# A change to a kernel

A Trainium2 kernel in raw Bass. Each change is traced through the code before it is run; then its result is given, and at the end why.

## The inputs

From the reference program:

~~~python
D_MODEL = 1024
BATCH = 1
SEQ = 512
DEPTH = 1
NSA_HEADS = 8
NSA_KV_GROUPS = 2
NSA_HEAD_DIM = 64
CMP_LEN = 32
CMP_STRIDE = 16
CMP_HIDDEN = 128
SLC_LEN = 64
N_SELECT = 16
WINDOW = 512
Q_BLOCK = 128
FORCE_SCORE = 1e4
HGRN_HEADS = 4
HGRN_KEY_DIM = 128
HGRN_VAL_DIM = 128
HGRN_CHUNK = 64
D_FF = -(-8 * D_MODEL // (3 * 256)) * 256
RMS_EPS = 1e-6
NSA_WIDTH = NSA_HEADS * NSA_HEAD_DIM
NSA_KV_WIDTH = NSA_KV_GROUPS * NSA_HEAD_DIM
HGRN_KEY_WIDTH = HGRN_HEADS * HGRN_KEY_DIM
HGRN_VAL_WIDTH = HGRN_HEADS * HGRN_VAL_DIM
MIX_WIDTH = NSA_WIDTH + HGRN_VAL_WIDTH
IN_SIZES = (NSA_WIDTH,) + (NSA_KV_WIDTH,) * 6 + (3 * NSA_HEADS, HGRN_KEY_WIDTH, HGRN_KEY_WIDTH, HGRN_VAL_WIDTH, HGRN_VAL_WIDTH)
IN_WIDTH = sum(IN_SIZES)
DEPTH_2 = 2
CHUNK = 64
EPS = 1e-6
ROPE_THETA = 10000.0
SB_HEAD_DIM = 64
SB_WIDTH = D_MODEL // 2
SB_HEADS = SB_WIDTH // SB_HEAD_DIM
DF_HEAD_DIM = 64
DF_WIDTH = D_MODEL - SB_WIDTH
DF_HEADS = DF_WIDTH // (2 * DF_HEAD_DIM)
D_FF_2 = 4 * D_MODEL
def setup_inputs(seed=0):
    out = dict(first_inputs(seed))
    for name, value in second_inputs(seed + 1).items():
        if name != "x":
            out[name + "_2"] = value
    return out
def setup_inputs(seed=0):
    import zlib
    import numpy as np
    out = dict(_drawn_inputs(seed))
    spreads = {}
    factors = {'norm_mix': 3.627,
     'q_norm': 8.0,
     'k_norm': 8.0,
     'hgrn_o_norm': 6.555,
     'norm_ffn': 3.841,
     'attn_norm_2': 5.419,
     'subln_norm_2': 64.0,
     'lam_q2_2': 29.674,
     'mlp_norm_2': 11.608,
     'final_norm_2': 8.019,
     'lam_q1_2': 4.921,
     'lam_k1_2': 5.487}
    for name, (base, spread) in spreads.items():
        noise = np.random.default_rng([zlib.crc32(name.encode()), seed]).standard_normal(out[name].shape)
        drawn = base * np.exp(spread * noise) if base else spread * noise
        out[name] = jnp.asarray(drawn.astype(out[name].dtype))
    for name, factor in factors.items():
        out[name] = (out[name] * factor).astype(out[name].dtype)
    return out
~~~

## The kernel

This version passes the check below. Parts that the changes do not touch are left out, as marked.

~~~python
import math
from contextlib import ExitStack
import numpy as np
import concourse.bass as bass
from concourse import mybir
F32 = mybir.dt.float32
F32R = mybir.dt.float32r
BF16 = mybir.dt.bfloat16
I32 = mybir.dt.int32
ALU = mybir.AluOpType
ACT = mybir.ActivationFunctionType
AX = mybir.AxisListType
# ... lines 13 to 15 left out
SV = 0.0
POOL_PART = 3
WIDTH, MB, FINE = 1, 2, 0
EARLY = 0
PICK = 3
SE = "G"
LIM = 3
AHEAD = 3
# ... lines 24 to 29 stand in the diff
        self.q = {e: [] for e in "PAVGS"}
        self.n = {}
# ... lines 32 to 37 stand in the diff
        t = 0.0
        for w in waits:
            if isinstance(w, list):
                t = max(t, self.when(w))
            elif w is not None:
                t = max(t, self.done[w] + PS_ if w[0] == "P" else self.due(w, "P"))
        return t
    def wait(self, e, waits):
        for w in waits:
            if w is None:
                continue
            if isinstance(w, list):
                self.wait(e, w)
                continue
            s, v = w
            self.clock[e] = max(self.clock[e], self.due(w, e))
# ... lines 54 to 56 left out
    def put(self, e, make, waits, sem=None, by=1, ns=100.0):
        self.wait(e, waits)
        if sem:
            self.clock["D"] = max(self.clock["D"], self.clock[e]) + ns
            end = self.clock["D"] + 2000.0
        else:
            self.clock[e] += ns
            end = self.clock[e]
# ... lines 65 to 70 left out
    def play(self, e, eng, sems):
        for s, v, make in self.q[e]:
            if make is None:
                eng.wait_ge(sems[s], v)
            elif v:
# ... lines 76 to 78 left out
class Pool:
    def __init__(self, bufs, *tickets):
        self.free = [(b, list(tickets)) for b in bufs]
    def grab(self):
        while not self.free:
            yield None
        return self.free.pop(min(range(len(self.free)), key=lambda i: self.q.when(self.free[i][1])) if PICK & 1 else 0)
    def grab_soon(self):
        while True:
# ... lines 88 to 94 stand in the diff
        self.free.append((b, list(tickets)))
class Turns:
    def __init__(self, q):
        self.q = q
        self.parts = []
    def spawn(self, gen):
        self.parts.append(gen)
        self.fresh = True
    def refuse(self, main):
        raise ValueError("no part can go on")
    def step(self, gen, times):
# ... lines 106 to 112 left out
        return r is not None
    def run(self, main):
        alive = True
# ... lines 116 to 133 stand in the diff
def decoder_program(nc, x_d, norm_mix, w_in, q_norm, k_norm, cmp_pos_k, cmp_pos_v, cmp_k_w1, cmp_k_w2,
                    cmp_v_w1, cmp_v_w2, lb_logits, hgrn_o_norm, w_out, norm_ffn, w_gate_up, w_down,
                    w_in_2, w_o_2, attn_norm_2, subln_norm_2, lam_q1, lam_k1, lam_q2, lam_k2, mlp_norm_2,
                    w_ff1_2, w_ff2_2, final_norm_2, rope_d, out_d):
    Q = Queues()
    Pool.q = Q
    TR = Turns(Q)
# ... lines 141 to 153 left out
    NR, NS = 4, 4
# ... lines 155 to 168 left out
    nsm = r.t("nsm", [128, 56])
    gate = r.t("gate", [128, 4, 24])
    gbc = Region(G0, HT0).t("gbc", [128, 1024])
# ... lines 172 to 180 left out
    htmp_ = [r.t("htmp%d" % i, [128, 1024]) for i in range(2)]
# ... lines 182 to 251 left out
    ps = [es.enter_context(nc.psum_tensor("ps%d" % i, [128, 512], F32)) for i in range(8)]
# ... lines 253 to 257 left out
    def mm(out, l, rr, st, sp, *w, sig=False):
        n = size(rr)
        ns = 2 * max(107.0, 0.833 * n) if l.dtype == F32 else max(107.0 if l.dtype == F32R else 56.0, 0.42 * n)
        return Q.put("P", lambda e: e.matmul(out, l, rr, start=st, stop=sp, skip_group_check=True), w, by=int(sig), ns=ns)
    def tr(out, in_, idn, *w, sig=False):
        return Q.put("P", lambda e: e.transpose(out, in_, idn), w, by=int(sig), ns=109.0 if in_.dtype == F32 else 56.0)
    def A(out, in_, func, *w, bias=None, scale=None, acc=None):
        kw = {}
        if bias is not None:
            kw["bias"] = bias
        if scale is not None:
            kw["scale"] = scale
        if acc is not None:
            kw["accum_out"] = acc
        return Q.put("A", lambda e: e.activation(out, in_, func, **kw), w, ns=53.0 + 0.83 * size(in_) + 95.0 * ("bias" in kw) + 95.0 * ("accum_out" in kw))
    def copyA(out, in_, *w):
        return A(out, in_, ACT.Copy, *w)
    def copyV(out, in_, *w, ns=None):
        return Q.put("V", lambda e: e.tensor_copy(out, in_), w, ns=ns or 70.0 + 1.04 * size(in_))
    def tt(eng, out, a, b, op, *w):
        ns = 70.0 + 1.04 * size(out) if eng == "V" else 300.0 + 165.0 * size(out) if op == ALU.pow else 150.0 + (1.66 if "broadcast" in str(op) else 2.1) * size(out)
        return Q.put(eng, lambda e: e.tensor_tensor(out, a, b, op), w, ns=ns)
    def ts(eng, out, a, s1, s2, op0, op1, *w):
        ns = 70.0 + 0.7 * size(out) if eng == "V" else 100.0 + size(out)
        if op1 is None:
            return Q.put(eng, lambda e: e.tensor_scalar(out, a, s1, s2, op0), w, ns=ns)
        return Q.put(eng, lambda e: e.tensor_scalar(out, a, s1, s2, op0, op1), w, ns=ns)
    def stt(out, a, s, b, op0, op1, *w):
        return Q.put("V", lambda e: e.scalar_tensor_tensor(out, a, s, b, op0, op1), w, ns=100.0 + 1.1 * size(out))
    def red(out, a, op, *w, negate=False):
        return Q.put("V", lambda e: e.tensor_reduce(out, a, AX.X, op, negate=negate), w, ns=70.0 + 1.04 * size(a))
    def recip(out, a, *w):
        return Q.put("V", lambda e: e.reciprocal(out, a), w, ns=120.0)
    def pick(out, mask, data, *w):
        return Q.put("V", lambda e: e.copy_predicated(out, mask, data), w, ns=70.0 + 1.04 * size(out))
    def scan(out, a, zero, *w):
        return Q.put("V", lambda e: e.tensor_tensor_scan(out, a, zero, 1.0, ALU.mult, ALU.add), w, ns=70.0 + 1.04 * size(out))
    def fill(eng, out, v, *w):
        return Q.put(eng, lambda e: e.memset(out, v), w, ns=140.0)
    def dma(out, in_, sem, *w, eng="S"):
        return Q.put(eng, lambda e: e.dma_start(out, in_), w, sem=sem, by=16, ns=20.0 + size(out) * 128 * 4 / 360.0)
    def select(out, in_, pattern, base, cm, fillv, *w):
        return Q.put("G", lambda e: e.affine_select(out=out, in_=in_, compare_op=ALU.is_ge, fill=fillv, base=base,
# ... lines 301 to 308 left out
    def rsqrt(out, ss, inv_n, *w):
        n = out.shape[1]
        p = out.shape[0]
        a = ts("G", out, ss, inv_n, EPS, ALU.mult, ALU.add, *w)
        return tt("G", out, out, cst[0:p, 0:1].to_broadcast([p, n]), ALU.pow, a, cst_ready)
    ld = []
    x_ready = []
    def cload(dst, src):
        ld.append(dma(dst, src, "c"))
# ... lines 318 to 330 left out
                o += c
            plan.append((2, n, pieces))
    def rows(w, nk):
# ... lines 334 to 339 stand in the diff
        freed = 0
        arrived = {}
        raw_free = [None] * NR
        sp_free = [None] * NS
        ready = [None] * NS
    W = Weights
    def load_next():
        i = W.loaded
        if i >= len(plan):
            return
        W.loaded += 1
        nk, n, pieces = plan[i]
        dst = raw[i % NR][:, 0:nk * n].rearrange("p (k n) -> p k n", k=nk)
        for o, c, src in pieces:
            W.arrived[i] = dma(dst[:, :, o:o + c], src, "raw%d" % (i % NR), W.raw_free[i % NR])
    def split_next():
        i = W.split
        if i >= len(plan):
            return
        while W.loaded <= i:
            load_next()
        W.split += 1
        s, nk, n = i % NS, plan[i][0], plan[i][1]
# ... lines 363 to 369 stand in the diff
        W.raw_free[i % NR] = b
        W.ready[s] = b
        load_next()
    def take_unit():
        i = W.used
        assert i < W.freed + NS
        while W.split <= i:
            split_next()
        W.used += 1
        return i % NS, W.ready[i % NS]
    def free_unit(t):
        W.sp_free[W.freed % NS] = t
        W.freed += 1
    def split_ahead():
        while W.split < min(W.freed + NS, len(plan)):
# ... lines 385 to 387 left out
    main_banks = Pool([0, 1, 2, 3])
    side_banks = Pool([4, 5, 6, 7])
    htmp = Pool(htmp_)
    ncell = [0]
    def nt(key, t, pool, xw, gw, hp=None):
        hp = hp or htmp
        h, hw = yield from hp.grab()
        c = nsm[:, ncell[0]:ncell[0] + 1]
        ncell[0] += 1
        yield from soon(xw, hw, slack=SV)
        a = A(h[:, :], x[:, t, :], ACT.Square, xw, hw, acc=c)
        rt = rsqrt(c, c, 1.0 / 1024, a)
        yield from soon(rt, gw, slack=SV)
        b = [stt(h[:, c0:c0 + 512], x[:, t, c0:c0 + 512], c, gbc[:, c0:c0 + 512], ALU.mult, ALU.mult, rt, gw, a) for c0 in (0, 512)]
        norm_read[t] = b[1]
        yield from transposed(key, t, pool, [h[:, 128 * k:128 * k + 128] for k in range(8)], b, lambda tk: hp.give(h, tk))
    def transposed(key, t, pool, srcs, sw, done):
        outs = []
        for half in range(2):
# ... lines 407 to 410 left out
            yield from soon(tk, slack=SV)
# ... lines 412 to 417 left out
            outs.append(a2)
        done(tk)
        hT_ready[(key, t)] = outs
    def mixed_pair(key, t, j, srcs, sw, hfree):
        yield from soon(sw)
        b, bw = yield from side_banks.grab_soon()
# ... lines 424 to 426 left out
        yield from soon(tk, slack=SV)
        src = ps[b][:, 0:256].rearrange("p (k n) -> p k n", k=2)
        hi = hTh[:, 2 * j:2 * j + 2, 128 * t:128 * t + 128]
        lo = hTl[:, 2 * j:2 * j + 2, 128 * t:128 * t + 128]
        a1 = copyA(hi, src, tk, hfree)
        a2 = tt("V", lo, src, f32(hi), ALU.subtract, a1, hfree)
# ... lines 433 to 441 stand in the diff
        return d[k]
    def passes(ks):
        return [(k, a, b) for k in ks for a, b in ((0, 0), (0, 1), (1, 0))]
# ... lines 445 to 451 stand in the diff
        if kind == "tok":
            fws = [128] * 4
        banks = [None] * len(fws)
        units = []
        def chunk(i, j, part, t0, t1):
            while len(units) <= j:
# ... lines 458 to 464 stand in the diff
                    if kind == "tok":
                        o = ps[b][:, 0:n]
                        l = hs[a][:, kt, 128 * i:128 * i + 128]
                        rr = ws[c][s][:, kk * n:kk * n + n]
                    else:
                        o = ps[b][0:fws[i], t0:t1]
                        l = ws[a][s][:, kk * n + 128 * i:kk * n + 128 * i + fws[i]]
                        rr = hs[c][:, kt, t0:t1]
                    end = kk == 1 and (a, c) == (1, 0)
                    tk = mm(o, l, rr, j == 0 and kk == 0 and (a, c) == (0, 0) and part == 0, j == 3 and end, rdy, bw, sig=end)
                if kk == 0:
                    split_ahead()
                    if FINE:
                        yield 1.0
            last[0] = tk
        last = [None]
        if halves:
            for part in range(2):
                yield from ready_for_unit(key, (2 * part, 2 * part + 1), None)
                for i in range(4):
                    if part == 0:
                        banks[i] = yield from main_banks.grab()
                for j in range(4):
                    for i in range(4):
                        yield from chunk(i, j, part, 256 * part, 256 * part + 256)
# ... lines 490 to 492 left out
                    if part == 1:
                        free_unit(last[0])
        else:
            for i0 in range(0, len(fws), width):
                here = range(i0, min(i0 + width, len(fws)))
                for j in range(4):
                    for i in here:
                        yield from ready_for_unit(key, [i] if kind == "tok" else range(4), order[j] if order else None)
                        if j == 0:
                            banks[i] = yield from main_banks.grab()
                        yield from chunk(i, j, 0, 0, 512)
                        yield 1.0
                        if i == len(fws) - 1:
                            free_unit(last[0])
# ... lines 507 to 510 left out
        tk = last[0]
# ... lines 512 to 523 left out
        split[k] = ((h, l), b)
    def first_usplits():
        split.clear()
        us.free = [(b, list(phase_w)) for b in us_]
# ... lines 528 to 544 stand in the diff
                            k == 0 and (a, c) == (0, 0), k == nk - 1 and (a, c) == (1, 0), rdy, ur, banks[b][1],
                            sig=(a, c) == (1, 0))
            split_ahead()
            return tk
        for k in range(nk - tail):
            units.append(take_unit())
            if k + 2 < nk:
# ... lines 552 to 558 stand in the diff
            units.append(take_unit())
# ... lines 560 to 578 stand in the diff
        def evac_for(gi):
            hold = {}
            def evac(i, b, tk):
                phase()
                if i < 2:
                    s, sw = yield from gtmp.grab()
                    a = A(s[:, :], ps[b][:, :], ACT.Silu, tk, sw)
                    main_banks.give(b, a)
                    hold[i] = (s, a)
                else:
# ... lines 589 to 591 left out
                    main_banks.give(b, a)
# ... lines 593 to 595 left out
        for gi in range(11):
            if gi == 10:
                TR.spawn(first_usplits())
            yield from group(key, "feat", 512, evac_for(gi), halves=(gi == 0), fws=[128] * 4)
    def up_relu2(key):
        def evac_for(gi):
            def evac(i, b, tk):
                phase()
                s, sw = yield from gtmp.grab()
                a = A(s[:, :], ps[b][:, :], ACT.Relu, tk, sw)
                main_banks.give(b, a)
# ... lines 607 to 611 left out
        for gi in range(8):
            if gi == 7:
                TR.spawn(first_usplits())
            yield from group(key, "feat", 512, evac_for(gi), halves=(gi == 0), fws=[128] * 4)
    phase_w = []
    def phase():
        if not phase_w:
            phase_w[:] = fence()
            gtmp.free = [(b, list(phase_w)) for b in gtmp_]
            htmp.free = [(b, list(phase_w)) for b in htmp_]
    def attend(items, ptp):
        done = [{}, {}, {}, {}]
        held = [0]
        def stage(n, f):
            for i, it in enumerate(items):
                if n:
                    yield from need(done[n - 1], i)
                elif AHEAD:
# ... lines 630 to 635 left out
        def grab():
            while held[0] >= LIM:
# ... lines 638 to 641 left out
        def give(b, *w):
            held[0] -= 1
            side_banks.give(b, *w)
        for it in items:
# ... lines 646 to 651 left out
    def transpose_item(it, ptp):
# ... lines 653 to 655 left out
        b, bw = yield from side_banks.grab_soon()
        yield from soon(bw)
        for j, (ap, w) in enumerate(bufs):
            tk = tr(ps[b][:, 128 * j:128 * j + 128], ap, ident[:, :], w, bw, sig=(j == nb - 1))
        it["p_done"](tk)
        yield from soon(tk, slack=SV)
# ... lines 662 to 666 left out
    def pv_item(it, ptp):
# ... lines 668 to 674 left out
        for j, (v, vw, c0, dv) in enumerate(it["v"]):
# ... lines 676 to 680 left out
        if o["left"] == 0:
            yield from soon(tk, slack=SV)
            yield from o["final"](b, tk)
    def split_item(it, ptp):
        blocks, m = it["blocks"], it["split"]
        it["pt"] = []
        for i in range(0, len(blocks), 4):
# ... lines 688 to 692 left out
            for j, (ap, w) in enumerate(part):
# ... lines 694 to 696 left out
            yield from soon(tk, slack=SV)
# ... lines 698 to 701 left out
    def pv_split(it, ptp):
# ... lines 703 to 708 left out
        for (hi, lo), rdy, n in it["pt"]:
            yield from soon(rdy, o["bw"])
            for e in range(0, n, n1):
                v, vw = it["v"](k)
                k += 1
                mm(ps[b][:, c0:c0 + n1], v, hi[0:m, e:e + n1], o["left"] == o["count"], False, rdy, vw, o["bw"])
# ... lines 715 to 718 left out
        if o["left"] == 0:
            yield from soon(tk, slack=SV)
# ... lines 721 to 724 left out
    def logits(b, bw, qi, heads, mask, qk, w):
# ... lines 726 to 729 left out
        for j, h in enumerate(heads):
# ... lines 731 to 759 left out
    def constants():
# ... lines 761 to 764 left out
        a = A(cst[:, 16:24], cst[:, 16:24], ACT.Exp, b0, b1)
        b = tt("V", l1, l0, l1, ALU.add, a)
        a = recip(l1, l1, b)
        a = tt("V", cst[:, 4:8], l0, l1, ALU.mult, a)
        lb_ready.append(ts("V", cst[:, 8:12], cst[:, 4:8], -1.0, 1.0, ALU.mult, ALU.add, a))
# ... lines 770 to 785 left out
    def mixer1():
# ... lines 787 to 800 left out
        def prep_q(t, s, a):
# ... lines 802 to 806 left out
            rt = rsqrt(c, c, 1.0 / 64, b)
# ... lines 808 to 815 left out
            outs = []
# ... lines 817 to 837 left out
        def prep_kv(t, s, a, vt):
# ... lines 839 to 844 left out
            rt = rsqrt(c, c, 1.0 / 64, b)
# ... lines 846 to 857 left out
            outs = []
# ... lines 859 to 871 left out
        def ev_cg(i, b, tk):
            if i < 2:
                z = cz[i]
                src = ps[b][:, :].rearrange("p (j r) -> p r j", r=2)
                ws = []
# ... lines 877 to 900 left out
        def compress():
# ... lines 902 to 943 left out
            rt = rsqrt(c, c, 1.0 / 64, o)
# ... lines 945 to 958 left out
            ws = []
# ... lines 960 to 989 left out
        def softmax_weights(it):
            qi, heads, N, br, g = it["qi"], it["heads"], 128 * (it["qi"] + 1), it["br"], it["g"]
            nh = len(heads)
            zc, bufs, P = cell(nh), [], []
# ... lines 994 to 1055 left out
        def fin_group(qi, g):
            def fin(b, tk):
                p, pw = yield from sq.grab()
                a = copyA(p[0:64, :], ps[b][64:128, :], tk, pw)
                ws = []
# ... lines 1061 to 1087 left out
        def ev_act(dst, ready):
            def evac(i, b, tk):
# ... lines 1090 to 1092 left out
                if i == 3:
                    TR.spawn(sig_f() if dst is hf else sig_q())
# ... lines 1095 to 1098 left out
        def sig_f():
            a = A(hf[:, :, :], hf[:, :, :], ACT.Sigmoid, *[hf_ready[i] for i in range(4)])
            yield 1.0
            for h in range(4):
                f_done[h] = ts("V", hf[:, h, :], hf[:, h, :], cst[:, 8 + h:9 + h], cst[:, 4 + h:5 + h], ALU.mult, ALU.add, a, lb_ready)
            yield 1.0
        def sig_q():
            for h in range(4):
                j, jw = yield from sq.grab()
                a = A(j[:, :], hq[:, h, :], ACT.Sigmoid, hq_ready[h], jw)
# ... lines 1109 to 1112 left out
        def ev_hi(t, b, tk):
            yield from need(lam_ready, 1)
            a = copyV(hv[:, t, :], ps[b][:, :], tk, lam_ready)
            main_banks.give(b, a)
            hv_ready[t] = a
        def ev_hg(t, b, tk):
            a = copyA(mixR1[:, t, :], ps[b][:, :], tk, lam_ready)
            main_banks.give(b, a)
# ... lines 1121 to 1126 left out
        def sig_g():
            for t in range(4):
                j, jw = yield from sq.grab()
                a = A(j[:, :], mixR1[:, t, :], ACT.Sigmoid, hg_raw[t], jw)
# ... lines 1131 to 1135 left out
        def hgrn():
# ... lines 1137 to 1139 left out
            def factors(s, lv):
                h = s["h"]
                f, q_ = hf[:, h, :], hq[:, h, :]
                if lv < 0:
                    yield from need(f_done, h)
                    yield from need(qq_done, h)
                    s["kk"] = ts("V", hk[:, :], f, -1.0, 1.0, ALU.mult, ALU.add, f_done[h], free["hk"])
# ... lines 1147 to 1163 left out
                halves = lambda ap: ap.rearrange("p (b s m) -> p b s m", s=2, m=m)
                qc, qw = yield from qcs.grab()
                s["qm"] = tt("V", qc[:, :].rearrange("p (b m) -> p b m", m=m), halves(q_)[:, :, 1, :], halves(f)[:, :, 1, :], ALU.mult,
# ... lines 1167 to 1169 left out
                else:
                    lhs, kw = yield from kbs.grab()
                    s["km"] = tt("G", halves(lhs[:, :])[:, :, 0, :], halves(hk[:, :])[:, :, 0, :], halves(hB[:, :])[:, :, 0, :], ALU.mult,
# ... lines 1173 to 1177 left out
            def products(s, lv):
# ... lines 1179 to 1182 left out
                yield from soon([s["kk"], qq_done[h]] if lv < 0 else s["at"] if lv == 9 else list(s[lv][2:4]))
# ... lines 1184 to 1190 left out
                elif lv == 9:
                    for t in range(4):
# ... lines 1193 to 1199 left out
                        for j, (l, i) in enumerate(lst):
                            tk = mm(ps[b][:, 128 * t:128 * t + 128], l, hv[:, i, 128 * h:128 * h + 128], t == 0 and j == 0, t == 3 and j == len(lst) - 1,
                                    s["at"], bw, [hv_ready[i] for i in range(4)], sig=(t == 3 and j == len(lst) - 1))
# ... lines 1203 to 1219 left out
            def taken(s, lv):
                b, tk = s[("b", lv)]
                yield from soon(tk, slack=SV)
                if lv < 0:
                    s["at"] = [tt("V", AT[:, :, :], ps[b][:, :].rearrange("p (t n) -> p t n", t=4), ident[:, :].unsqueeze(1).to_broadcast([128, 4, 128]),
                                  ALU.mult, tk, free["AT"])]
                elif lv < 7:
# ... lines 1227 to 1230 left out
                    s["at"] = [pick(dst, msk.unsqueeze(1).to_broadcast([128, 4, 64 // m, m]), src, tk, s["at"], lm_ready)]
                elif lv == 7:
                    s["at"].append(copyA(AO1[:, :], ps[b][:, 0:256], tk, free["AT"]))
                elif lv == 8:
                    s["at"].append(copyA(AO2[:, :, :], ps[b][:, :].rearrange("p (t n) -> p t n", t=2), tk, free["AT"]))
# ... lines 1236 to 1238 left out
                side_banks.give(b, s["at"][-1])
            def finish(h, b, tk):
# ... lines 1241 to 1244 left out
                a = A(j[:, :], ps[b][:, :], ACT.Square, tk, jw)
                a = red(c, j[:, :].rearrange("p (t e) -> p t e", t=4), ALU.add, a)
                rt = rsqrt(c, c, 1.0 / 128, a)
                yield from soon(rt, slack=SV)
                a = tt("V", j[:, :].rearrange("p (t e) -> p t e", t=4), ps[b][:, :].rearrange("p (t e) -> p t e", t=4),
                       c.unsqueeze(2).to_broadcast([128, 4, 128]), ALU.mult, rt, a)
# ... lines 1251 to 1255 left out
                if h == 3:
                    hgrn_done.append(fence())
                    for t in range(4):
                        x_ready[t] = dma(x[:, t, :], x_d[0, t * 128:(t + 1) * 128, :], "x%d" % t, free["AT"], free["hk"])
            steps = [(H[h], lv) for h in range(4) for lv in list(range(-1, 9)) + [None, 9]]
            for i in range(len(steps) + 2):
                if i < len(steps) and steps[i][1] is not None:
                    yield from factors(*steps[i])
                if 1 <= i <= len(steps) and steps[i - 1][1] is not None:
                    yield from products(*steps[i - 1])
                if i >= 2 and steps[i - 2][1] is not None:
                    yield from taken(*steps[i - 2])
        proj_done = {}
        def mix_tiles():
# ... lines 1270 to 1277 left out
            for t in TORD:
                for j in range(2):
                    w = yield from need(mixed, ("L", j, t))
                    src, hi, lo = (m[:, 2 * j:2 * j + 2, 128 * t:128 * t + 128] for m in (mixLT, hTh, hTl))
                    a = copyA(hi, src, w, hfree)
                    hT_ready[("m1", t, j)] = [tt("G", lo, src, f32(hi), ALU.subtract, a, hfree)]
# ... lines 1284 to 1289 stand in the diff
        yield from group("n1", "feat", 512, ev_act(hf, hf_ready), width=WIDTH, fws=[128] * 4)
        yield from group("n1", "feat", 512, ev_act(hq, hq_ready), width=WIDTH, fws=[128] * 4)
        yield from group("n1", "tok", 512, ev_hg, width=WIDTH)
        yield from group("n1", "feat", 280, ev_cg, width=WIDTH, fws=[128, 128, 24])
# ... lines 1294 to 1299 stand in the diff
    def out_product(mkey, key, gain, hp):
        added = {}
        def part(t, half, js, units, b, bw):
# ... lines 1303 to 1309 stand in the diff
                        tk = mm(ps[b][:, :], (hTh, hTl)[a][:, 2 * j + kk, 128 * t:128 * t + 128], (whi, wlo)[c][s][:, 512 * kk:512 * kk + 512],
                                (i, kk, a, c) == (0, 0, 0, 0), end, rdy, bw, sig=end or (kk, a) == (1, 1))
                    split_ahead()
                units[i] = (s, rdy, tk)
                yield 1.0
            xs = x[:, t, 512 * half:512 * half + 512]
            added[(t, half)] = tt("V", xs, ps[b][:, :], xs, ALU.add, tk, x_ready[t], added.get((t, half)))
            main_banks.give(b, added[(t, half)])
        for half in range(2):
            units = [take_unit() for _ in range(2)]
            for t in range(4):
                b, bw = yield from main_banks.grab()
                yield from part(t, half, (2, 3), [u[:2] for u in units] if t < 3 else units, b, bw)
            for u_ in units:
                free_unit(u_[2])
        units = [[take_unit() for _ in range(2)] for _ in range(2)]
        for n, t in enumerate(TORD):
            for half in range(2):
                b, bw = yield from main_banks.grab()
                us2 = [u_[:2] for u_ in units[half]]
                yield from part(t, half, (0, 1), us2, b, bw)
                if n == 3:
                    for u_ in us2:
                        free_unit(u_[2])
            hT_free[t] = us2[1][2]
            if n == 0:
                R["gw"] = dma(gbc[:, :], gain.partition_broadcast(128), "g", list(gfree))
            TR.spawn(nt(key, t, side_banks, [added[(t, 0)], added[(t, 1)]], R["gw"], hp))
    gfree = []
    def fence():
        return [(e, Q.n[e]) for e in "PAVG"]
    def mixer2(l):
# ... lines 1342 to 1349 left out
        sg_load = dma(subg[:, :], subln_norm_2[l].partition_broadcast(128), "sub", begin)
        sg_ready = ts("V", subg[:, :], subg[:, :], 1.0 - lam_init[l], None, ALU.mult, None, sg_load)
        stack_of, st_ready, v_ready, mixed = {}, {}, {}, {}
        def ev_qk(name, half):
            def evac(t, b, tk):
# ... lines 1355 to 1360 left out
                if name == "D":
# ... lines 1362 to 1371 left out
                    main_banks.give(b, c)
                    a = tt(RA, o3, o3, p3, ALU.add, a, c)
                    rof.give(rp, a)
                    src, sw = o3, [a]
                (sq_, sh, sl), sgw = yield from sg.grab()
                dup = lambda ap: ap.rearrange("p h (e d) -> p h e d", e=2)
                kb2 = src[:, 4:8, :].unsqueeze(2).to_broadcast([128, 4, 2, 64])
                hi = copyA(sq_[:, :, 0:64], src[:, 0:4, :], sw, sgw)
                hk2 = copyA(dup(sh[:, :, :]), kb2, sw, sgw)
                lo = tt(RL, sq_[:, :, 64:128], src[:, 0:4, :], f32(sq_[:, :, 0:64]), ALU.subtract, hk2, sgw, sw)
# ... lines 1382 to 1384 left out
                else:
                    main_banks.give(bank, lo, lk)
                TR.spawn(stack_tile(name, half, t, (sq_, sh, sl), [lo, lk], sk, skw))
            return evac
        def ev_sqk(half):
            def evac(i, b, tk):
# ... lines 1391 to 1408 left out
                main_banks.give(b, c)
                sdone.setdefault(half, []).extend(done)
# ... lines 1411 to 1418 left out
        def stack_tile(name, half, t, st, w, sk, skw):
            yield from soon(w)
            outs = []
            for i in range(3):
# ... lines 1423 to 1425 left out
                yield from soon(tk, slack=SV)
# ... lines 1427 to 1429 left out
                outs.append(o)
            sg.give(st, tk)
            st_ready[(name, half, t)] = outs
        def ev_v(name, dst):
            def evac(t, b, tk):
                f = copyA if t % 2 else copyV
                a = f(dst[:, t, :], ps[b][:, :], tk, begin)
                main_banks.give(b, a)
# ... lines 1438 to 1458 left out
        def sb_weights(it):
            qi, hs, half, N = it["qi"], it["heads"], it["half"], 128 * (it["qi"] + 1)
            b, tk, w = it["bank"]
            yield from soon(tk, slack=SV)
# ... lines 1463 to 1465 left out
            a = A(bt[:, 0:nh * N], ps[b][:, 0:nh * N], ACT.Sigmoid, tk, btw, scale=0.125)
            k = A(kp[:, 0:nh * N], ps[b][:, 0:nh * N], ACT.Sigmoid, tk, kpw, scale=-0.125)
# ... lines 1468 to 1504 left out
        def df_weights(it):
# ... lines 1506 to 1508 left out
            P = []
            n = 0
            for b, view, tk, maps in it["banks"]:
                yield from soon(tk, slack=SV)
# ... lines 1513 to 1516 left out
                for j in range(len(maps)):
                    e = A(p[:, j * N:(j + 1) * N], view[:, j, :], ACT.Exp, a, pw, bias=ns[:, j:j + 1], scale=0.125, acc=zc[:, n:n + 1])
                    P.append((p, j * N))
# ... lines 1520 to 1523 left out
            a = stt(c, zc[:, 0:nh], cst[:, 12 + l:13 + l], c, ALU.mult, ALU.mult, a, lam_ready)
            z0 = it["Z"]
            for j, h in enumerate(hs):
                (p0, o0), (pp1, o1) = P[j], P[nh + j]
                m = stt(p0[:, o0:o0 + N], pp1[:, o1:o1 + N], c[:, j:j + 1], p0[:, o0:o0 + N], ALU.mult, ALU.add, a)
                zt = copyV(z0[:, h:h + 1], zc[:, j:j + 1])
            if len(it["banks"]) == 2:
                p2.give(P[1][0], m)
            it["o"]["zt"].append(zt)
            it["blocks"] = [(P[j][0][:, P[j][1] + 128 * i:P[j][1] + 128 * i + 128], m) for j in range(nh) for i in range(qi + 1)]
            p0 = P[0][0]
            it["p_done"] = lambda tk: p2.give(p0, tk)
            it["v"] = vblocks(hs, qi, lambda h, k: vD[:, k, 256 * half + 128 * h:256 * half + 128 * h + 128], w, lambda h: 128 * h, 128)
        def fin_df(qi, half, Z, o):
            def fin(b, tk):
# ... lines 1539 to 1544 left out
                s = A(p[:, 256:512], p[:, 0:256], ACT.Square, a, pw)
                c = cell(2)
                s = red(c, p[:, 256:512].rearrange("p (h d) -> p h d", h=2), ALU.add, s)
                rt = rsqrt(c, c, 1.0 / 128, s)
                yield from soon(rt, slack=SV)
                m = tt("V", p3, p3, c.unsqueeze(2).to_broadcast([128, 2, 128]), ALU.mult, rt, a)
# ... lines 1551 to 1576 left out
        def mix_tiles():
            yield from need(proj_done, 0)
            hfree = list(hT_free)
            for j, t in [(j, t) for j in (2, 3) for t in range(4)] + [(j, t) for j in (0, 1) for t in TORD]:
                    if (j, t) == (0, TORD[0]):
                        htm.free = [(h, fence()) for h in htmB_]
                    mix = (mixL2, mixR2)[j // 2]
                    w = yield from need(mixed, ("SD"[j // 2], j % 2, t))
# ... lines 1585 to 1599 stand in the diff
    for c0 in (2328, 1816, 1304, 2840):
        cols(w_in[0], [(c0, 512)])
    cols(w_in[0], [(512, 256), (1280, 24)])
    cols(w_in[0], [(0, 512)])
# ... lines 1604 to 1624 left out
    for t in range(4):
        x_ready.append(dma(x[:, t, :], x_d[0, t * 128:(t + 1) * 128, :], "x%d" % t))
        if t == 0:
            g_ready = dma(gbc[:, :], norm_mix[0].partition_broadcast(128), "g")
# ... lines 1629 to 1641 left out
    for i, l in enumerate((lam_q1, lam_k1, lam_q2, lam_k2)):
        cload(lamb[i], l.rearrange("a d -> (a d)").partition_broadcast(128))
    c_in = ld[-1]
# ... lines 1645 to 1659 stand in the diff
            yield from soon(W.arrived[i], slack=SV)
            while W.split <= i:
                split_next()
# ... lines 1663 to 1668 left out
    def whole():
# ... lines 1670 to 1675 left out
        yield from shift(side_banks, main_banks, 4 - MB)
        yield from up_gated("f1")
        def after1(key, gain):
            def after(t, ws):
                x_ready[t] = None
                if t == 0:
                    R["gw"] = dma(gbc[:, :], gain.partition_broadcast(128), "g", norm_read)
                TR.spawn(nt(key, t, side_banks, ws, R["gw"]))
# ... lines 1684 to 1690 stand in the diff
            if l == 0:
                yield from after_rows(32, 4, after1("a1", attn_norm_2[1]))
            else:
                def after(t, ws):
# ... lines 1695 to 1701 stand in the diff
    with es:
        names = sorted(set(s for e in "PAVGS" for s, v, _ in Q.q[e] if s))
        sems = {s: es.enter_context(nc.semaphore("sem_" + s)) for s in names}
        block = es.enter_context(nc.Block())
        @block.sync
        def _(eng):
            Q.play("S", eng, sems)
        @block.gpsimd
        def _(eng):
            Q.play("G", eng, sems)
        @block.scalar
        def _(eng):
            Q.play("A", eng, sems)
        @block.tensor
        def _(eng):
            Q.play("P", eng, sems)
        @block.vector
        def _(eng):
            Q.play("V", eng, sems)
# ... lines 1721 to 1734 left out
def kernel(**inputs):
# ... lines 1736 to 1746 left out
    for i, (shape, dtype) in enumerate(_OUTS):
# ... lines 1748 to 1753 left out
~~~

## The check

Each version is built for the chip and then run in the instruction-level simulator with its race detector on. The run must end, and the outputs must be finite and agree with the reference within bounds. A version can fail by a data race, a semaphore race, a deadlock, NaN or inf, wrong values, a read of memory that it has not written, or a refusal by the build. The simulator fills memory that was never written with NaN and refuses most reads of bytes that still belong to an earlier tile.

## Change 1, to the kernel above

~~~diff
--- before.py
+++ after.py
@@ -24,6 +24,8 @@
 TORD = [0, 1, 2, 3]
 TO = {"P": 250.0, "A": 130.0, "V": 90.0, "G": 140.0, "S": 0.0}
 PS_ = 100.0
+M0, M1, M2, M3 = 0.0, 0.0, 0.0, 0.0
+PP2 = 4
 RA, RL, RK = 'G', 'G', 'G'
 class Queues:
     def __init__(self):
@@ -32,6 +34,7 @@
         self.seen = {e: {} for e in "PAVGS"}
         self.clock = {e: 0.0 for e in "PAVGSD"}
         self.done = {}
+        self.margin = self.base = 0.0
     def due(self, w, e):
         return self.done[w] + (0.0 if w[0] == e else TO[e] + (70.0 if w[0] == "P" else 0.0))
     def when(self, waits):
@@ -88,7 +91,7 @@
             while not self.free:
                 yield None
             t, i = min((self.q.when(f[1]), i) for i, f in enumerate(self.free))
-            if not PICK & 2 or t <= self.q.clock["P"]:
+            if not PICK & 2 or t + self.q.margin <= self.q.clock["P"]:
                 return self.free.pop(i)
             yield ("at", t)
     def give(self, b, *tickets):
@@ -116,18 +119,25 @@
         while alive or self.parts:
             moved, times, before = False, [], self.q.clock["P"]
             self.fresh = False
+            tight = self.q.margin == 0.0
             for g in list(self.parts):
                 r = self.step(g, times)
                 if r is None:
                     self.parts.remove(g)
                 moved |= r is not False
             if moved and self.q.clock["P"] > before:
+                self.q.margin = self.q.base
                 continue
             if alive:
                 r = self.step(main, times)
                 alive = r is not None
                 moved |= r is not False
-            if not moved and not self.fresh:
+            if moved:
+                self.q.margin = self.q.base
+            elif not self.fresh:
+                if not tight:
+                    self.q.margin = 0.0
+                    continue
                 if not times:
                     self.refuse(main if alive else None)
                 self.q.clock["P"] = max(self.q.clock["P"], min(times))
@@ -334,6 +344,7 @@
         for k in range(nk):
             plan.append((1, 1024, [(0, 1024, w[128 * k:128 * k + 128, :].unsqueeze(1))]))
     class Weights:
+        mixing = False
         loaded = 0
         split = 0
         used = 0
@@ -363,7 +374,7 @@
         n *= nk
         rw, hi, lo = raw[i % NR][:, 0:n], whi[s][:, 0:n], wlo[s][:, 0:n]
         a = copyA(hi, rw, W.arrived[i], W.sp_free[s])
-        v = n * POOL_PART // 64 * 8
+        v = n * (PP2 if W.mixing else POOL_PART) // 64 * 8
         b = [tt("V", lo[:, v:], rw[:, v:], f32(hi)[:, v:], ALU.subtract, a, W.sp_free[s])]
         if v:
             b.append(tt("G", lo[:, 0:v], rw[:, 0:v], f32(hi)[:, 0:v], ALU.subtract, a, W.sp_free[s]))
@@ -433,9 +444,9 @@
         side_banks.give(b, a2)
         hT_ready[(key, t, j)] = [a2]
     norm_read = [None] * 4
-    def soon(*tickets, slack=0.0):
-        while Q.when(tickets) > Q.clock["P"] + slack:
-            yield ("at", Q.when(tickets) - slack)
+    def soon(*tickets, slack=None):
+        while Q.when(tickets) + (Q.margin if slack is None else -slack) > Q.clock["P"]:
+            yield ("at", Q.when(tickets) - (slack or 0.0))
     def need(d, k):
         while (k >= len(d) if isinstance(d, list) else k not in d):
             yield None
@@ -445,7 +456,7 @@
     def ready_for_unit(key, tiles, j):
         for t in tiles:
             hr = yield from need(hT_ready, (key, t) if j is None else (key, t, j))
-            yield from soon(hr)
+            yield from soon(hr, slack=0.0)
             Q.wait("P", hr)
     def group(key, kind, n, evac, width=4, halves=False, fws=None, order=None):
         hs, ws = (hTh, hTl), (whi, wlo)
@@ -458,7 +469,7 @@
                 units.append(take_unit())
             s, rdy = units[j]
             b, bw = banks[i]
-            yield from soon(rdy, bw)
+            yield from soon(rdy, bw, slack=0.0)
             for kk in range(2):
                 kt = 2 * (order[j] if order else j) + kk
                 for a, c in ((0, 0), (0, 1), (1, 0)):
@@ -528,17 +539,17 @@
         for k in range(2):
             yield from usplit(k)
         yield 1.0
-    def after_rows(nk, tail, after):
+    def after_rows(nk, tail, after, by_half=False):
         banks = {}
         for p in (main_banks, side_banks):
             for i in range(4):
                 b = yield from p.grab()
                 banks[b[0]] = b
         units = []
-        def chunk(k, t):
+        def chunk(k, t, halves=(0, 1)):
             s, rdy = units[k]
             hl, ur = split[k]
-            for half in range(2):
+            for half in halves:
                 b = 2 * t + half
                 for a, c in ((0, 0), (0, 1), (1, 0)):
                     tk = mm(ps[b][:, :], hl[a][:, 128 * t:128 * t + 128], (whi, wlo)[c][s][:, 512 * half:512 * half + 512],
@@ -552,7 +563,7 @@
                 yield from usplit(k + 2)
             for t in range(4):
                 tk = chunk(k, t)
-                yield 1300.0
+                yield 1.0
             free_unit(tk)
             us.give(split[k][0], tk)
         for k in range(nk - tail, nk):
@@ -560,19 +571,19 @@
             if k not in split:
                 yield from usplit(k)
         for t in range(4):
-            for k in range(nk - tail, nk):
-                tk = chunk(k, t)
-                if t == 3:
-                    free_unit(tk)
-                yield 1300.0
             ws = []
-            for half in range(2):
-                b = 2 * t + half
-                xs = x[:, t, 512 * half:512 * half + 512]
-                ws.append(tt("V", xs, ps[b][:, :], xs, ALU.add, tk))
-                (main_banks if b < 4 else side_banks).give(b, ws[-1])
+            for halves in (((0,), (1,)) if by_half and t == 3 else ((0, 1),)):
+                for k in range(nk - tail, nk):
+                    tk = chunk(k, t, halves)
+                    if t == 3 and halves[-1] == 1:
+                        free_unit(tk)
+                    yield 1.0
+                for half in halves:
+                    b = 2 * t + half
+                    xs = x[:, t, 512 * half:512 * half + 512]
+                    ws.append(tt("V", xs, ps[b][:, :], xs, ALU.add, tk))
+                    (main_banks if b < 4 else side_banks).give(b, ws[-1])
             after(t, ws)
-        return tk
     u_ready = {}
     gtmp = Pool(gtmp_)
     def up_gated(key):
@@ -1284,6 +1295,7 @@
                     yield 1.0
         TR.spawn(nsa())
         TR.spawn(hgrn())
+        Q.base = M1
         yield from shift(main_banks, side_banks, 4 - MB)
         TR.spawn(mix_tiles())
         yield from group("n1", "tok", 512, ev_hi, width=WIDTH)
@@ -1294,6 +1306,7 @@
         yield from group("n1", "tok", 512, ev_q, width=WIDTH)
         yield from group("n1", "tok", 512, ev_kv, width=WIDTH)
         proj_done[0] = True
+        Q.base = M0
         gfree[:] = fence()
         htm = Pool(htmp_, fence())
         yield from out_product("m1", "f1", norm_ffn[0], htm)
@@ -1303,7 +1316,7 @@
             for i, j in enumerate(js):
                 yield from ready_for_unit(mkey, [t], j)
                 s, rdy = units[i]
-                yield from soon(rdy, bw)
+                yield from soon(rdy, bw, slack=0.0)
                 for kk in range(2):
                     for a, c in ((0, 0), (0, 1), (1, 0)):
                         end = (i, kk, a) == (1, 1, 1)
@@ -1585,15 +1598,18 @@
                     srcs = [mix[:, t, 256 * (j % 2) + 128 * k:256 * (j % 2) + 128 * k + 128] for k in range(2)]
                     yield from mixed_pair(mkey, t, j, srcs, w, hfree)
         TR.spawn(attention())
+        Q.base = M2
         yield from shift(main_banks, side_banks, 4 - MB)
         TR.spawn(mix_tiles())
         yield from group(key, "tok", 512, ev_v("D", vD), width=WIDTH)
         yield from group(key, "tok", 512, ev_qk("D", 0), width=WIDTH)
         yield from group(key, "tok", 512, ev_qk("D", 1), width=WIDTH)
         yield from group(key, "tok", 512, ev_v("S", vS), width=WIDTH)
+        Q.base = M3
         yield from group(key, "feat", 512, ev_sqk(0), width=WIDTH, fws=[128] * 4)
         yield from group(key, "feat", 512, ev_sqk(1), width=WIDTH, fws=[128] * 4)
         proj_done[0] = True
+        Q.base = M0
         gfree[:] = fence()
         yield from out_product(mkey, "f%d" % (2 + l), mlp_norm_2[l], htm)
     w1_ready = [None, None]
@@ -1645,15 +1661,22 @@
     out_tickets = []
     def final(t, xw, gw):
         h, hw = yield from htmp.grab()
-        c = nsm[:, ncell[0]:ncell[0] + 1]
-        ncell[0] += 1
-        yield from soon(xw, hw, slack=SV)
-        a = A(h[:, :], x[:, t, :], ACT.Square, xw, hw, acc=c)
-        rt = rsqrt(c, c, 1.0 / 1024, a)
+        c = nsm[:, ncell[0]:ncell[0] + 2]
+        ncell[0] += 2
+        parts = [slice(0, 512), slice(512, 1024)]
+        sq_ = []
+        for i, p in enumerate(parts):
+            yield from soon(xw[i], hw, slack=SV)
+            sq_.append(A(h[:, p], x[:, t, p], ACT.Square, xw[i], hw, acc=c[:, i:i + 1]))
+        a = tt("V", c[:, 0:1], c[:, 0:1], c[:, 1:2], ALU.add, sq_)
+        rt = rsqrt(c[:, 0:1], c[:, 0:1], 1.0 / 1024, a)
         yield from soon(rt, gw, slack=SV)
-        b = stt(h[:, :], x[:, t, :], c, gbc[:, :], ALU.mult, ALU.mult, rt, gw, a)
-        out_tickets.append(dma(out_d[0, 128 * t:128 * t + 128, :], h[:, :], "out%d" % t, b))
-        htmp.give(h, out_tickets[-1])
+        outs = []
+        for p in parts:
+            b = stt(h[:, p], x[:, t, p], c[:, 0:1], gbc[:, p], ALU.mult, ALU.mult, rt, gw, sq_)
+            outs.append(dma(out_d[0, 128 * t:128 * t + 128, p], h[:, p], "out%d" % t, b))
+        out_tickets.extend(outs)
+        htmp.give(h, outs)
         yield 1.0
     def first_splits():
         for i in range(NS):
@@ -1684,7 +1707,9 @@
             return after
         yield from after_rows(22, 4, after1("a0", attn_norm_2[0]))
         for l in range(2):
+            W.mixing = True
             yield from mixer2(l)
+            W.mixing = False
             phase_w.clear()
             yield from shift(side_banks, main_banks, 4 - MB)
             yield from up_relu2("f%d" % (2 + l))
@@ -1695,7 +1720,7 @@
                     if t == 0:
                         R["gw"] = dma(gbc[:, :], final_norm_2.partition_broadcast(128), "g", norm_read)
                     TR.spawn(final(t, ws, R["gw"]))
-                yield from after_rows(32, 4, after)
+                yield from after_rows(32, 4, after, by_half=True)
     TR.run(whole())
     assert W.used == len(plan)
     Q.wait("S", out_tickets)
~~~

### Trace

1. Hunks in order.
 - Globals: `M0..M3 = 0.0` and `PP2 = 4`. `Queues` gains `margin` and `base`.
 - `grab_soon` and `run`: the margin enters the readiness test and the retry.
 - `Weights.mixing`: the Vector/GpSimd split point `v` of `lo`.
 - `soon`: its default slack becomes `None`, and three callers pass `slack=0.0`.
 - `after_rows`: `by_half`, `chunk(..., halves)`, yields of 1.0, and `return tk` gone. It touches banks 0 to 7.
 - `Q.base` set in both mixers.
 - `final`: two cells of `nsm`, two squares, two output DMAs on `"out%d" % t`.
 - `whole`: `W.mixing` toggled and `by_half=True` on the last call.

2. Margin. Can the new scheduler state change an order or loop for ever while the kernel is built? `base` only ever takes M0 to M3, all 0.0, so `margin` stays 0.0 and `tight` is always True. The retry `if not tight:` is never entered. In `soon`, `Q.when(tickets) + 0.0 > clock` is the old test at slack 0, and with an explicit slack it is `when - slack > clock`, also the old test. `elif not self.fresh` under `if moved ... ` has the old condition. The scheduler decides as it did before.

3. Split of weights. With n = 1024, POOL_PART gives v = 1024*3//64*8 = 384; PP2 gives 1024*4//64*8 = 512. Vector writes `lo[:, v:]` and GpSimd `lo[:, 0:v]`, which do not overlap. Both wait on `a` and `W.sp_free[s]`, and `b` holds both tickets, so `W.ready[s] = b` covers both. `W` is assigned after the class and before `whole` runs. Only the split point has moved.

4. `after_rows` with `by_half`, nk = 32, tail = 4. For t = 0, 1, 2 the outer loop makes one trip with halves (0,1): k = 28..31, then adds on banks 2t and 2t+1 waiting on the last `tk`. For t = 3 the first trip has halves (0,), k = 28..31 into bank 6. The signalling matmul is (a,c) == (1,0), so `tk` is the ticket of bank 6's last product at k = 31. The add on bank 6 waits on it while TensorE goes on to bank 7, a different bank. The second trip is bank 7.

5. Are units freed early, or twice? `t == 3 and halves[-1] == 1` is false on trip (0,) and true on trip (1,), for k = 28..31 in order: four frees, each with the bank-7 matmul that reads the unit last. In the calls without `by_half` it is true on the only trip. The earlier k loop calls `chunk(k, t)` with the default halves and frees as before. The start flag is set only at k == 0, once per bank, so accumulation is unchanged. The printed callers do not use the returned `tk`.

6. `final`, data order. `ws` is [half 0, half 1] in every case, so `xw[0]` covers columns 0..511 and `xw[1]` columns 512..1023. Square i writes `h[:, p]` and cell i; the Vector add waits on `sq_`, both tickets. `rsqrt` is given a [128,1] slice and waits on `a`; its pow waits on its own multiply-add. Each `stt` waits on rt, gw and `sq_`, so overwriting the squares in `h` is ordered. The sum of two half sums is the former sum.

7. Cells. `ncell` in the printed lines: `nt` runs for n1, f1, a0, f2, a1 and f3, four tiles each, giving 24. `final` adds 8 where it added 4, so 32 of the 56 columns. Whether other code takes cells from `nsm` is in left-out lines.

8. `final`, tickets. `htmp.give(h, outs)` stores `[[o0, o1]]`; `when` and `wait` both recurse into lists, so the shape is legal. Each `dma` waits for its own `stt`, and its slice of `h` is not written again before `hw` is waited on.

9. Semaphore counts on `out0`. Before the change tile 0 made one DMA: increment 16, ticket ("out0", 16). Now the first DMA's ticket is ("out0", 16) and the second's ("out0", 32). The second waits only for its own `stt` on Vector, not for the first DMA to complete. A [128,512] fp32 store is 256 KiB, and the second `stt` is modelled at about 660 ns (100 + 1.1*512) against about 2000 ns of DMA completion, so both are in flight together.

10. Who waits on the value 16? `htmp` has two buffers, so the third `final` takes a returned one and its first `A(..., xw[0], hw)` waits on `hw = [[("out0",16), ("out0",32)]]`, in that order. `Q.wait("S", out_tickets)` likewise walks 16 then 32 for each tile. The printed part of `wait` takes each ticket singly, with no maximum per semaphore; the lines that append the wait are left out, though `play` turns a stored pair into `eng.wait_ge(sems[s], v)`. A wait for 16 therefore comes before the wait for 32.

11. Can that 16 be met by different increments? The Trainium skill's page on DMA says each engine's last descriptor posts its own +1, that completion is not FIFO per issuing engine, and that two DMAs in flight sharing a semaphore can satisfy the earlier threshold with the later one's increments; it asks for one semaphore per in-flight slot. Both stores go out on the sync queue, and nothing orders the second's increments with the wait for 16. The data is still safe, because the wait for 32 follows before `h` is rewritten or the program ends. The wait for 16 itself is ambiguous.

12. Does the passing code do this elsewhere? Weight pieces share `raw%d`, but `W.arrived[i]` keeps only the last ticket, a wait for the total; the next load on that semaphore waits on `raw_free`, issued after the wait. For the constants, `c_in = ld[-1]` is the last ticket so far. The four x tiles have four semaphores. The intermediate wait with a second DMA in flight is new in the printed lines.

13. Deadlock and values. Tickets exist only once their instruction has been emitted, so no queue waits on a later one in a cycle; the arithmetic is unchanged. No bank or slot conflict was found. The one fault is the shared `out%d` semaphore, with waits at both 16 and 32. It arises on every schedule, since nothing orders the second's increments with the wait for 16. The forecast is a semaphore race, with doubt over whether the detector treats stores on one queue as ordered and over the left-out lines of `wait`.

Verdict before the run: it fails with a semaphore race (chance of passing: 36 in 100).

### Result

The version failed with a semaphore race.

~~~text
SemaphoreRace: Activation (I-5351) waits for semaphore $106 sem_out0 >= 16, which can be met by SP (I-1180) (incremented it to 16) and also by SP (I-1182) (incremented it to 32): on hardware the wait may pass after either.
~~~

## Trying a fix

Steps 9 to 11 found this fault. Activation I-5351, waiting for `sem_out0` >= 16, is the reuse of `h` through `hw`; SP I-1180 and I-1182 are tile 0's two stores, reaching 16 and 32. Only the total may be waited for, both there and in `Q.wait("S", out_tickets)`.

~~~diff
--- before.py
+++ after.py
@@ -1676,6 +1676,6 @@
             b = stt(h[:, p], x[:, t, p], c[:, 0:1], gbc[:, p], ALU.mult, ALU.mult, rt, gw, sq_)
             outs.append(dma(out_d[0, 128 * t:128 * t + 128, p], h[:, p], "out%d" % t, b))
-        out_tickets.extend(outs)
-        htmp.give(h, outs)
+        out_tickets.append(outs[-1])
+        htmp.give(h, outs[-1])
         yield 1.0
     def first_splits():
~~~

Each tile's stores now leave one ticket, 32 on its own `out%d`. A wait for 32 needs both increments, so no increment is left uncounted, and it covers both halves of `h` and both output slices. `W.arrived[i]` already uses a last ticket this way. No semaphore is added. What remains is a second fault that the race hid, such as a further user of `nsm` cells in left-out lines or a slip in the new `after_rows` order; neither looks likely. Chance of passing: 90 in 100.

The patched version passed the check.

The run confirms that keeping only `outs[-1]` removes the reported race and that nothing else in change 1 fails the check; the patched version was not run on a chip. It is a cure: no wait for 16 is left on these semaphores in the printed lines. It gives up only the first store's own ticket, and no overlap, since the buffer's reuse already waited for 32. Both edited lines were tested together, neither alone.

## Why change 1 failed

Where DMAs share a semaphore, a wait for at least a count is safe from an increment that it does not count only when that increment is ordered after the wait, or after the increments that the wait counted. Here the second store's increment is ordered after neither. The Trainium skill's page on DMA gives the ground: completion is not FIFO per issuing engine. Before the change each tile had one store, so every wait was for the full 16.

On a chip the printed loop still waits for 32 before `h` is rewritten and before the end, so no data appears at risk. The early 16 decides nothing (not run).

The trace in hindsight. Steps 9 to 11 decided it, and they hold. Recounted: 384 and 512 columns of split, 32 cells of 56, 256 KiB per store, about 663 ns per `stt`. Step 10 rested partly on the left-out end of `wait`; step 7's count took the n1 calls of `nt` from left-out lines. Steps 6 and 13 are too strong on one point: adding two fp32 half sums may round differently from one running sum, so the arithmetic is not strictly unchanged. The patched version's outputs stayed within the bounds. The first result settles the doubt in step 13 for this wait: the detector does not take the increments of these two stores on the sync queue as ordered, and the wait for 16 is emitted on its own. The patched version passed with the rest of the change in place, which agrees with step 13's finding of no other fault.

To carry over. When one DMA is split into several on the same semaphore, check every wait for an intermediate count: each later increment must be ordered after that wait, or after the increments that it counts. Where neither holds, wait for the full total or give each DMA its own semaphore.
